# A change to a kernel

A Trainium2 kernel in Tile. Each change is traced through the code before it is run; then its result is given, and at the end why.

## The inputs

From the reference program:

~~~python
D_MODEL = 1024
BATCH = 1
SEQ = 256
DEPTH = 4
N_MIXERS = 3
N_CONV_LAYERS = (DEPTH + 2) // 3
N_LRU_LAYERS = (DEPTH + 1) // 3
N_MLA_LAYERS = DEPTH // 3
CONV_WIDTH = 3
LRU_WIDTH = 1280
LRU_BLOCKS = 10
LRU_BLOCK_W = LRU_WIDTH // LRU_BLOCKS
LRU_CONV_WIDTH = 4
LRU_C = 8.0
MLA_HEADS = 8
Q_LORA_RANK = 384
KV_LORA_RANK = 256
QK_NOPE_DIM = 128
QK_ROPE_DIM = 64
V_HEAD_DIM = 128
ROPE_THETA = 10000.0
Q_BLOCK = 128
D_FF = ((8 * D_MODEL // 3 + 255) // 256) * 256
NORM_EPS = 1e-6
DEPTH_2 = 2
GRID_W = 64
CTX_LEN = 256
N_MIXERS_2 = 2
N_ATT_LAYERS = (DEPTH_2 + 1) // 2
N_MLSTM_LAYERS = DEPTH_2 // 2
ATT_HEADS = 8
ATT_KV_HEADS = 2
ATT_GROUP = ATT_HEADS // ATT_KV_HEADS
ATT_HEAD_DIM = D_MODEL // ATT_HEADS
ROPE_PAIRS_PER_AXIS = ATT_HEAD_DIM // 4
MLSTM_HEADS = 4
MLSTM_V_DIM = D_MODEL // MLSTM_HEADS
MLSTM_QK_DIM = MLSTM_V_DIM // 2
MLSTM_CONV_W = 3
MLSTM_CHUNK = 64
D_FF_2 = 2816
N_MOD = 9
DEEPNORM_ALPHA = (2.0 * DEPTH_2) ** 0.25
LN_EPS = 1e-5
RMS_EPS = 1e-6
def setup_inputs(seed=0):
    out = dict(first_inputs(seed))
    for name, value in second_inputs(seed + 1).items():
        if name != "x":
            out[name + "_2"] = value
    return out
def setup_inputs(seed=0):
    import zlib
    import numpy as np
    out = dict(_drawn_inputs(seed))
    spreads = {}
    factors = {'lru_conv_b': 8.0,
     'lru_gate_a_b': 8.0,
     'lru_gate_x_b': 8.0,
     'mla_q_norm': 8.0,
     'mla_kv_norm': 8.0,
     'mla_qn_norm': 8.0,
     'mla_qr_norm': 8.0,
     'mla_kn_norm': 8.0,
     'mla_kr_norm': 8.0,
     'ctx_2': 5.026,
     'ada_b_2': 6.459,
     'att_q_gain_2': 25.854,
     'att_k_gain_2': 26.404,
     'ml_conv_w_2': 2.725,
     'ml_conv_b_2': 64.0,
     'ml_norm_g_2': 47.738}
    for name, (base, spread) in spreads.items():
        noise = np.random.default_rng([zlib.crc32(name.encode()), seed]).standard_normal(out[name].shape)
        drawn = base * np.exp(spread * noise) if base else spread * noise
        out[name] = __import__('jax').numpy.asarray(drawn.astype(out[name].dtype))
    for name, factor in factors.items():
        out[name] = (out[name] * factor).astype(out[name].dtype)
    return out
~~~

## The kernel

This version passes the check below. Parts that the changes do not touch are left out, as marked.

~~~python
import math
from contextlib import ExitStack, contextmanager
import numpy as np
import concourse.bass as bass
import concourse.tile as tile
from concourse import mybir
F32 = mybir.dt.float32
F32R = mybir.dt.float32r
BF16 = mybir.dt.bfloat16
I32 = mybir.dt.int32
AF = mybir.ActivationFunctionType
ALU = mybir.AluOpType
AX = mybir.AxisListType
P = 128
D = 1024
KD = 8
DFF = 2816
NCH = DFF // P
ALPHA = 4.0 ** 0.25
# ... lines 20 to 50 left out
class K:
    def __init__(self, ctx, tc, A, out, taps):
        self.ctx, self.tc, self.nc, self.A, self.out, self.taps = ctx, tc, tc.nc, A, out, taps
        self.cp = ctx.enter_context(tc.tile_pool(name="cp", bufs=1))
        self.wp = ctx.enter_context(tc.tile_pool(name="wp", bufs=1))
        self.ps = ctx.enter_context(tc.tile_pool(name="ps", bufs=1, space=bass.MemoryType.PSUM))
        dr = ctx.enter_context(tc.tile_pool(name="dr", bufs=1, space=bass.MemoryType.DRAM))
        self.mrow = [[dr.tile([72 * P], F32, name=f"mrow{l}{v}", tag=f"mrow{l}{v}") for v in range(2)] for l in range(2)]
        self.ph = None
        self.blk = None
        self.fill = []
# ... lines 62 to 67 stand in the diff
        with self.tc.tile_pool(name=name, bufs=1) as p:
            self.blk = p
            yield
    @contextmanager
    def phase(self, name):
        with self.tc.tile_pool(name=name, bufs=1) as p:
            old, self.ph = self.ph, p
            self.pool_lo = POOL_LO[name.rstrip("0123_")]
            yield
            self.ph = old
    def t(self, shape, tag, bufs=1, dt=F32):
        return self.ph.tile(shape, dt, name=tag, tag=tag, bufs=bufs)
    def b(self, shape, tag, bufs=1, dt=F32):
        return self.blk.tile(shape, dt, name=tag, tag=tag, bufs=bufs)
    def c(self, shape, tag, bufs=1, dt=F32):
        return self.cp.tile(shape, dt, name=tag, tag=tag, bufs=bufs)
    def mm_bank(self):
# ... lines 85 to 90 stand in the diff
        n = 3 * len(terms)
        i = 0
        for lh, ll, rh, rl in terms:
            for a, b in ((lh, rh), (lh, rl), (ll, rh)):
                ins = self.nc.tensor.matmul(out, a, b, start=(i == 0), stop=(i == n - 1))
                i += 1
        return ins
# ... lines 98 to 100 left out
    def pipeline(self, items, lag):
        depth = max(len(it) for it in items)
        for i in range(len(items) + lag * (depth - 1)):
            for s in range(depth):
                j = i - s * lag
                if 0 <= j < len(items) and s < len(items[j]):
                    items[j][s]()
    def rsqrt(self, src, n, scale, eps, tag):
        nc = self.nc
# ... lines 110 to 116 stand in the diff
        r = raw[:, 0 : views[1] * views[2]].rearrange("p (k c) -> p k c", c=views[2])
        n = views[2] // parts
        for i in range(parts):
            self.nc.sync.dma_start(r[:, :, i * n : (i + 1) * n], views[0][:, :, i * n : (i + 1) * n])
# ... lines 121 to 138 left out
    def b_unit(self, w, c0, parts=1):
        raw = self.load_raw((w[:, c0 : c0 + 256].rearrange("(k p) c -> p k c", p=P), KD, 256), parts)
        return [lambda j=j: self.split_w(raw[:, :, j * P : (j + 1) * P], "b") for j in range(2)]
    def a_unit(self, w, c0):
        raw = self.load_raw((w[:, c0 : c0 + 256].rearrange("(k p) c -> p k c", p=P), KD, 256))
        ts = [self.split_w(raw[:, 4 * j : 4 * j + 4, :], "b") for j in range(2)]
        return lambda k: (ts[k // 4][0][:, k % 4, :], ts[k // 4][1][:, k % 4, :])
    def rows(self, w, r, n, c0=0, c1=D, kind="a"):
        raw = self.load_raw((w[r * P : (r + n) * P, c0:c1].rearrange("(r p) c -> p r c", p=P), n, c1 - c0))
        out = []
        for j in range(n):
            hi, lo = self.split_w(raw[:, j : j + 1, :], kind)
            out.append((hi[:, 0, :], lo[:, 0, :]))
        return out
    def consts(self):
# ... lines 154 to 157 left out
        self.mhalf = self.c([P, 8], "mhalf")
        nc.vector.memset(self.mhalf, -0.5)
        self.ones = self.c([P, P], "ones")
        nc.vector.memset(self.ones, 1.0)
        rows = []
        f = lambda a: a.rearrange("a (k p) -> (a k) p", p=P)
        ff = lambda a: a.rearrange("a b (k p) -> (a b k) p", p=P)
        rows += [("mix_norm", f(A["mix_norm"]), 32), ("conv_w", ff(A["conv_w"]), 48), ("pad0", None, 48)]
        rows += [("lru_conv_w", ff(A["lru_conv_w"]), 40), ("lru_conv_b", f(A["lru_conv_b"]), 10)]
        rows += [("lru_ba", A["lru_gate_a_b"][0], 10), ("lru_bx", A["lru_gate_x_b"][0], 10)]
        rows += [("lam", f(A["lru_lambda"]), 10), ("q_norm", f(A["mla_q_norm"]), 3), ("kv_norm", f(A["mla_kv_norm"]), 2)]
        rows += [("qn", A["mla_qn_norm"], 1), ("kn", A["mla_kn_norm"], 1)]
        rows += [("ml_conv_w", ff(A["ml_conv_w_2"]), 24), ("ml_conv_b", f(A["ml_conv_b_2"]), 8), ("ml_norm_g", f(A["ml_norm_g_2"]), 8)]
        rows += [("ffn_norm", f(A["ffn_norm"]), 32), ("pad1", None, 97)]
        rows += [("ada_b", f(A["ada_b_2"]), 144), ("ln_g", ff(A["ln_g_2"]), 48), ("ln_b", ff(A["ln_b_2"]), 48)]
        rows += [("c", f(A["c_2"]), 8), ("c_ctx", A["c_ctx_2"].rearrange("(k p) -> k p", p=P), 8)]
        assert sum(n for _, _, n in rows) == 640
# ... lines 175 to 177 left out
        st = [stage[:, i] for i in range(5)]
        nc.vector.memset(st[0], 0.0)
        nc.gpsimd.memset(st[2], 0.0)
        off = 0
        later = []
        for name, view, n in rows:
            self.vidx[name] = off
            a = 0
            while a < n:
                i, r = (off + a) // P, (off + a) % P
                m = min(n - a, P - r)
                if view is not None:
                    if i == 0:
                        nc.scalar.dma_start(st[i][r : r + m, :], view[a : a + m, :])
                    else:
                        later.append((st[i][r : r + m, :], view[a : a + m, :]))
# ... lines 194 to 197 left out
        def finish(i):
            tr = self.tr_bank()
            nc.tensor.transpose(tr[:, 0:P], st[i], self.ident)
            nc.vector.tensor_copy(self.vecs[:, i * P : (i + 1) * P], tr[:, 0:P])
        finish(0)
        self.load_vecs = lambda: [nc.gpsimd.dma_start(a, b) for a, b in later]
        self.late = lambda: [finish(i) for i in (1, 2, 3, 4)]
    def vec(self, name, j=0, n=1):
# ... lines 206 to 212 stand in the diff
        for k2 in range(KD // 2):
            tr = self.tr_bank().rearrange("p (a n) -> p a n", a=2)
            for kk in range(2):
# ... lines 216 to 218 left out
            for kk in range(2):
                k = 2 * k2 + kk
                g = gain(k)
                hi = xh[:, k, 0:256]
                nc.scalar.activation(hi, tr[:, kk, :], AF.Copy, scale=g)
                nc.vector.scalar_tensor_tensor(xl[:, k, 0:256], tr[:, kk, :], g, hi.bitcast(F32), ALU.mult, ALU.subtract)
        return xh, xl
# ... lines 226 to 234 left out
        tr = self.tr_bank()
# ... lines 236 to 242 left out
    def down(self, hid, wts, tiles, evac, bank=None):
        for t in tiles:
            for f in range(2):
                dn = (bank or self.dn_bank)()
                self.mm3(
                    dn,
                    [
                        (h[0][:, t * P : (t + 1) * P], h[1][:, t * P : (t + 1) * P],
                         w[0][:, f * 512 : (f + 1) * 512], w[1][:, f * 512 : (f + 1) * 512])
                        for h, w in zip(hid, wts)
                    ],
                )
                evac(t, f, dn)
    def down_last(self, hid, wts):
        tf = [(t, f) for t in range(2) for f in range(2)]
        banks = [self.mm_bank() for _ in tf]
        for c, (h, w) in enumerate(zip(hid, wts)):
            for (t, f), bank in zip(tf, banks):
                ts, fs = slice(t * P, (t + 1) * P), slice(f * 512, (f + 1) * 512)
                for i, (a, b) in enumerate(((0, 0), (0, 1), (1, 0))):
# ... lines 263 to 270 left out
    def hid_tiles(self, bufs=4):
        return self.t([P, 512], "hh", bufs=bufs, dt=F32R), self.t([P, 512], "hl", bufs=bufs, dt=F32R)
    def run_fill(self, n):
        for i in range(n):
            if self.fill:
                load, go = self.fill.pop(0)
# ... lines 277 to 279 left out
    def proj_b(self, outs, blocks, xt, c0, c1):
        xh, xl = xt
        for k in range(KD):
            for out, (wh, wl) in zip(outs, blocks):
                for i, (a, b) in enumerate(((wh, xh), (wh, xl), (wl, xh))):
                    ins = self.nc.tensor.matmul(
                        out, a[:, k, :], b[:, k, c0:c1], start=(k == 0 and i == 0), stop=(k == KD - 1 and i == 2)
                    )
        return ins
    def ffn1(self, l, ctx=None):
        nc, A = self.nc, self.A
        wgu, wdn = A["ffn_w_gu"][l], A["ffn_w_down"][l]
        with self.phase(f"ffn{l}"):
            xh, xl = self.to_xt(self.res, lambda k: self.vec("ffn_norm", l * 8 + k))
            rs = self.rms_stats(self.res)
            pend = None
            for c0 in range(0, DFF, 512):
                n = min(512, DFF - c0)
                kt = 1024 // n
                banks = [[self.mm_bank()[:, 0:n] for _ in range(2)] for _ in range(2)]
                for kr in range(0, KD, 2 * kt):
# ... lines 301 to 306 left out
                    for ks in (0, kt):
                        for i in range(2):
                            wh, wl = self.split_w(raws[i][:, ks : ks + kt, :], "b")
                            for t in range(2):
                                ts = slice(t * P, (t + 1) * P)
                                for kk in range(kt):
                                    k = kr + ks + kk
                                    for p, (a, b) in enumerate(((xh, wh), (xh, wl), (xl, wh))):
                                        nc.tensor.matmul(
                                            banks[i][t], a[:, k, ts], b[:, kk, :],
                                            start=(k == 0 and p == 0), stop=(k == KD - 1 and p == 2),
                                        )
                wts = []
# ... lines 320 to 330 left out
                hids = []
                for b2 in range(n // 256):
# ... lines 333 to 339 left out
                    hh, hl = self.hid_tiles()
# ... lines 341 to 344 left out
                pend = (hids, wts)
# ... lines 346 to 361 left out
    def conv_layer(self, l, j):
        nc, A = self.nc, self.A
        w, wo = A["conv_w_in"][j], A["conv_w_out"][j]
        tap = lambda i, f: self.vec("conv_w", (j * 3 + i) * 8 + f)
        with self.phase(f"conv{j}"):
# ... lines 367 to 373 left out
            pend = None
            for g in range(KD // 2):
                units = [self.b_unit(w, s * D + g * 256, 2 if l == g == 0 and s == 1 else 1) for s in (1, 2, 0)]
                hh, hl = self.hid_tiles()
                wts = None
                if g == 0:
                    bk = [self.mm_bank() for _ in range(4)]
                    first = [[bk[0][:, 0:256], bk[2][:, 0:256], bk[2][:, 256:512]], [bk[1][:, 0:256], bk[3][:, 0:256], bk[3][:, 256:512]]]
# ... lines 382 to 385 left out
                for jj in range(2):
                    f = 2 * g + jj
                    if g == 0:
                        outs = first[jj]
                    else:
                        ch, bb = self.mm_bank(), self.mm_bank()
                        outs = [ch[:, 0:256], ch[:, 256:512], bb[:, 0:256]]
# ... lines 393 to 407 left out
                    if jj == 0:
                        wts = self.rows(wo, 2 * g, 2)
                    if pend and jj == 1:
                        self.down(*pend, (0, 1), self.add_res)
                pend = ([(hh[:, i * 256 : (i + 1) * 256], hl[:, i * 256 : (i + 1) * 256]) for i in range(2)], wts)
# ... lines 413 to 450 left out
    def lru_layer(self, l):
        nc, A = self.nc, self.A
        w, wo = A["lru_w_in"][0], A["lru_w_out"][0]
        W = 1280
        tap = lambda i, f: self.vec("lru_conv_w", i * 10 + f)
        with self.phase("lru"):
# ... lines 457 to 464 left out
            def gates(g):
# ... lines 466 to 481 left out
            for g in range(5):
# ... lines 483 to 485 left out
                if g == 0:
                    bank2 = self.mm_bank()
                    outs = [bank[:, 0:256], bank2[:, 0:256]]
                    self.proj_b(outs, [b() for b in blocks], xt, 0, 256)
                else:
                    outs = [bank[:, 0:256], bank[:, 256:512]]
# ... lines 492 to 503 left out
            pend = []
            for g in range(5):
# ... lines 506 to 524 left out
                hh, hl = self.hid_tiles()
                self.hilo(hh, hl, gate.rearrange("p a n -> p (a n)"))
                wts = self.rows(wo, 2 * g, 2)
# ... lines 528 to 575 left out
    def rope64(self, x, t, n, bufs=2):
# ... lines 577 to 590 left out
    def mla_layer(self, l):
        nc, A = self.nc, self.A
        wd, wq, wkv, wo = A["mla_w_down"][0], A["mla_w_uq"][0], A["mla_w_ukv"][0], A["mla_w_o"][0]
        sc = 1.0 / math.sqrt(192.0)
        i128, i64 = 128.0**-0.5, 64.0**-0.5
        with self.phase("mla"):
            xh, xl = self.to_xt(self.res, lambda k: self.vec("mix_norm", l * 8 + k))
# ... lines 598 to 653 left out
            def kv_item(q4, hp, t):
                ts = slice(t * P, (t + 1) * P)
                h0 = q4 * 4 + hp * 2
                st = {}
                def s0():
                    if q4 not in wkvs:
                        wkvs[q4] = self.rows(wkv, 0, 2, q4 * 1024, (q4 + 1) * 1024)
                    wts = wkvs[q4]
                    bank = self.mm_bank()
                    cw = slice(hp * 512, (hp + 1) * 512)
                    self.mm3(bank, [(ch[:, 3 + k, ts], cl[:, 3 + k, ts], wts[k][0][:, cw], wts[k][1][:, cw]) for k in range(2)])
# ... lines 665 to 674 left out
                    st["kn"] = kn
                def s1():
                    tr = self.tr_bank()
                    for i in range(2):
                        nc.tensor.transpose(tr[:, i * P : (i + 1) * P], st["kn"][:, i, :], self.ident)
# ... lines 680 to 683 left out
            def q_item(q4, hp, t):
                ts = slice(t * P, (t + 1) * P)
                h0 = q4 * 4 + hp * 2
                st = {}
                def s0():
                    if q4 not in wqs:
                        wqs[q4] = []
                        for k in range(3):
                            wqs[q4] += self.rows(wq, k, 1, q4 * 768, (q4 + 1) * 768)
                    wts = wqs[q4]
                    bank = self.mm_bank()[:, 0:384]
                    cw = slice(hp * 384, (hp + 1) * 384)
                    self.mm3(bank, [(ch[:, k, ts], cl[:, k, ts], wts[k][0][:, cw], wts[k][1][:, cw]) for k in range(3)])
# ... lines 697 to 712 left out
                    st["qn"], st["ro"] = qn, self.rope64(qr, t, 2, 3)
                def s1():
                    tr = self.tr_bank()
                    for i in range(2):
                        nc.tensor.transpose(tr[:, i * P : (i + 1) * P], st["qn"][:, i, :], self.ident)
                    nc.tensor.transpose(tr[:, 256:384], st["ro"].rearrange("p a b -> p (a b)"), self.ident)
# ... lines 719 to 723 left out
            def attend(h):
                hp = slice((h % 2) * 64, (h % 2) * 64 + 64)
                st = {}
                def s0():
                    for t in range(2):
                        n = (t + 1) * P
                        ts = slice(t * P, (t + 1) * P)
                        s = self.mm_bank()[:, 0:n]
                        nc.tensor.matmul(s, QT[:, h, ts], KT[:, h, 0:n], start=True, stop=False)
                        nc.tensor.matmul(s, QR[hp, h // 2, ts], krt[hp, 0:n], start=False, stop=True)
                        p = self.t([P, 256], "p", bufs=6)
                        if t:
                            nc.scalar.copy(p[:, 0:P], s[:, 0:P])
                        nc.vector.tensor_tensor(p[:, t * P : n], s[:, t * P : n], mask, ALU.add)
                        nb = self.t([P, 1], "nb", bufs=4)
                        nc.vector.tensor_reduce(nb, p[:, 0:n], AX.X, ALU.max)
                        nc.vector.tensor_scalar(nb, nb, -sc, None, ALU.mult)
                        sm = self.t([P, 1], "sm", bufs=4)
                        nc.scalar.activation(p[:, 0:n], p[:, 0:n], AF.Exp, bias=nb, scale=sc, accum_out=sm)
                        nc.vector.reciprocal(sm, sm)
                        nc.vector.tensor_scalar(p[:, 0:n], p[:, 0:n], sm, None, ALU.mult)
                        st[t] = p
                def s1():
                    pt = self.t([P, 2, 256], "pt", bufs=2)
                    for t in range(2):
                        n = (t + 1) * P
                        tr = self.tr_bank()
                        for kt in range(t + 1):
                            nc.tensor.transpose(tr[:, kt * P : (kt + 1) * P], st[t][:, kt * P : (kt + 1) * P], self.ident)
                        nc.scalar.copy(pt[:, 0 : t + 1, t * P : (t + 1) * P], tr[:, 0:n].rearrange("p (a b) -> p a b", b=P))
                    st["pt"] = pt
                def s2():
                    pt = st["pt"]
                    o = self.dn_bank()[:, 0:256]
                    nc.tensor.matmul(o, V[0][:, h, :], pt[:, 0, :], start=True, stop=False)
                    nc.tensor.matmul(o[:, P:256], V[1][:, h, :], pt[:, 1, P:256], start=False, stop=True)
                    self.hilo(oh[:, h, :], ol[:, h, :], o)
                return [s0, s1, s2]
            def out_item(g):
                def s0():
                    wts = self.rows(wo, 2 * g, 2)
                    self.down([(oh[:, 2 * g + i, :], ol[:, 2 * g + i, :]) for i in range(2)], wts, (0, 1), self.add_res)
                return [s0]
            unit(448, 64)
            unit(256, 0)
            rkv = norms((1, 2))
            unit(0, 0)
            kq = self.c([P, 2, KD, 256], "xh")
            oo = self.c([P, 2, KD, 256], "xl", dt=F32R)
            KT, QT, oh, ol = kq[:, 0], kq[:, 1], oo[:, 0], oo[:, 1]
            c_xt((3, 4))
            norms((0,))
            k_rope(rkv)
            q4t = [(q4, hp, t) for q4 in range(2) for hp in range(2) for t in range(2)]
            kv = [kv_item(*a) for a in q4t]
            qi = [q_item(*a) for a in q4t]
            at = [attend(h) for h in range(8)]
            first = kv[3][0]
            def third():
                first()
                c_xt((0, 1, 2))
            kv[3][0] = third
            items = kv[0:4] + qi[0:4]
            items += [kv[4], at[0], kv[5], kv[6], at[1], kv[7], qi[4], at[2], qi[5], qi[6], at[3], qi[7]]
            items += [at[4], out_item(0), at[5], out_item(1), at[6], at[7]]
            self.pipeline(items, 2)
            for g in (2, 3):
                out_item(g)[0]()
# ... lines 792 to 801 left out
    def ada_finish(self, l):
        nc = self.nc
        fold = self.fold.rearrange("p a b -> p (a b)")
        rows = self.c([P, 2, 512], "adaacc")
        for v in range(2):
# ... lines 807 to 817 left out
            row = rows[:, v, 0:P]
            nc.vector.tensor_copy(row[0:nk], tr[0:nk, 0:P])
            nc.sync.dma_start(self.mrow[l][v][0 : nk * P].rearrange("(k p) -> k p", p=P), row[0:nk])
    def ada_unit(self, l, u):
# ... lines 822 to 824 left out
        st = {}
# ... lines 826 to 831 left out
        def step(q):
# ... lines 833 to 838 left out
            def go(raw):
                if q == 0:
                    st["acc"] = self.c([P, 2, 512], "adaacc")
                acc = st["acc"]
                for k in range(2):
                    for v in range(both):
# ... lines 845 to 847 left out
                        elif v == 0:
# ... lines 849 to 855 left out
        return [step(q) for q in range(4)]
# ... lines 857 to 860 left out
    def ln_rows(self, l, i, factor):
        g = self.b([P, D], "lng")
        b = self.b([P, D], "lnb")
        self.bc_row(g, self.A["ln_g_2"][l, i], D)
        self.bc_row(b, self.A["ln_b_2"][l, i], D)
        if factor != 1.0:
            self.nc.scalar.mul(g, g, factor)
            self.nc.scalar.mul(b, b, factor)
        return g, b
    def ln_stats(self, t):
        nc = self.nc
        z = self.res[t]
        st = self.c([P, 2, 6], "bst", bufs=2)
        for f in range(2):
            nc.vector.bn_stats(st[:, f, :], z[:, f * 512 : (f + 1) * 512])
        mv = self.c([P, 2], "mv", bufs=2)
        nc.vector.bn_aggr(mv, st.rearrange("p a b -> p (a b)"))
        return mv, self.rsqrt(mv[:, 1:2], 1, 1.0, 1e-5, "lnr")
# ... lines 879 to 886 stand in the diff
        nc.vector.tensor_scalar(a, self.mod[l][:, v, ms * 8 : ms * 8 + 8], 1.0, None, ALU.add)
        if ln is None:
            return a, self.mod[l][:, v, msh * 8 : msh * 8 + 8]
        b = self.c([P, 8], f"modb{v}", bufs=2)
        o = (ln[0] * 3 + ln[1]) * 8
# ... lines 892 to 896 left out
    def mod_xt(self, xt, v, a, b, src=None, pool=None):
        nc = self.nc
        xh, xl = xt
        src = src or self.res[2 * v : 2 * v + 2]
        cols = slice(v * 256, (v + 1) * 256)
        for k2 in range(KD // 2):
# ... lines 903 to 917 left out
            self.hilo(xh[:, ks, cols], xl[:, ks, cols], xm)
    def residual(self, v, ln):
        nc = self.nc
        for t in (2 * v, 2 * v + 1):
            if ln is None:
                nc.scalar.mul(self.res[t], self.res[t], ALPHA)
# ... lines 924 to 929 stand in the diff
            fs = slice(f * 512, (f + 1) * 512)
            tmp = self.t([P, 516], "gtmp", bufs=3)[:, 0:512]
            nc.vector.tensor_tensor(tmp, dn, gates[t // 2][:, fs], ALU.mult)
            e = nc.vector if fast else nc.gpsimd
            e.tensor_tensor(self.res[t][:, fs], self.res[t][:, fs], tmp, ALU.add)
        return evac
    def finish(self, downs, nv, l, ln, ms, msh, nres):
        rows = self.ln_rows(*ln, ALPHA)
# ... lines 938 to 949 stand in the diff
            self.residual(0, rows)
            if nres == 2:
                self.residual(1, rows)
        return xt, late
    def ffn2(self, l, i, mg, xt, late, order, after):
        nc, A = self.nc, self.A
        wi, wo = A["ffn_w_in_2"][l, i], A["ffn_w_out_2"][l, i]
# ... lines 957 to 963 stand in the diff
            nc.scalar.activation(sl, ga[:, 0:N], AF.Silu)
            nc.vector.scalar_tensor_tensor(hd, sl, 0.5, up[:, 0:N], ALU.mult, ALU.mult)
            self.hilo(hh[:, 0:N], hl[:, 0:N], hd)
        pend = None
        with self.phase(f"ffn_{l}{i}"):
            for g in range(NCH // 2):
                c = 2 * g
                gu = self.b_unit(wi, c * P), self.b_unit(wi, DFF + c * P)
                hids, wts = [], None
                if g == 0:
                    ws = [gu[i][j]() for j in range(2) for i in range(2)]
                    banks = [self.mm_bank() for _ in range(4)]
                    for i_, v in enumerate(order):
# ... lines 977 to 980 left out
                    for j in range(2):
                        hids.append(self.hid_tiles())
                        elementwise(banks[2 * j], banks[2 * j + 1], *hids[j])
                    wts = self.rows(wo, c, 2)
                    self.gates = [self.gate_bc(l, mg, v) for v in range(nv)]
                    evac, fast = self.add_gated(self.gates), self.add_gated(self.gates, True)
                else:
                    for j in range(2):
                        bank = [self.mm_bank() for _ in range(2)]
                        for i_ in range(2):
                            self.proj_b([bank[i_][:, 0:N]], [gu[i_][j]()], xt, 0, N)
# ... lines 992 to 998 stand in the diff
                    self.stop_ahead = g == 8
                    self.run_fill(4)
# ... lines 1001 to 1010 stand in the diff
        w, wo = A["att_w_in_2"][0], A["att_w_out_2"][0]
        i128 = 128.0**-0.5
        xh, xl = xt
        with self.phase("att"):
# ... lines 1015 to 1024 left out
            def proj_item(u, t, pre=None):
                ts = slice(t * P, (t + 1) * P)
                st = {}
                def s0():
# ... lines 1029 to 1032 left out
                    bank = self.mm_bank()[:, 0:256]
                    self.mm3(bank, [(xh[:, k, ts], xl[:, k, ts], *units[u](k)) for k in range(KD)])
# ... lines 1035 to 1057 left out
                    st["qs"] = qs
                def s1():
                    dst = KT if u == 4 else QT[:, 2 * u : 2 * u + 2, :]
                    tr = self.tr_bank()
                    for i in range(2):
                        nc.tensor.transpose(tr[:, i * P : (i + 1) * P], st["qs"][:, i * P : (i + 1) * P], self.ident)
                    nc.scalar.copy(dst[:, :, ts], tr[:, 0:256].rearrange("p (a b) -> p a b", b=P))
                return [s0] if u == 5 else [s0, s1]
            ot = []
            pts = {}
            def attend(g, t, hh):
# ... lines 1069 to 1071 left out
                h = 4 * g + hh
                st = {}
                def s0():
                    s = self.mm_bank()[:, 0:n]
                    nc.tensor.matmul(s, QT[:, h, t * P : (t + 1) * P], KT[:, g, k0:512], start=True, stop=True)
                    nb = self.t([P, 1], "nb", bufs=4)
                    nc.vector.tensor_reduce(nb, s, AX.X, ALU.max)
                    nc.vector.tensor_scalar(nb, nb, -i128, None, ALU.mult)
                    p = self.t([P, 516], "gtmp", bufs=3)[:, 0:n]
                    sm = self.t([P, 1], "sm", bufs=4)
                    nc.scalar.activation(p, s, AF.Exp, bias=nb, scale=i128, accum_out=sm)
                    nc.vector.reciprocal(sm, sm)
                    nc.vector.tensor_scalar(p, p, sm, None, ALU.mult)
                    st["p"] = p
                def s1():
                    if hh == 0:
                        pts[g, t] = [self.b([P, D], n_).rearrange("p (a n) -> p a n", a=2) for n_ in ("lng", "lnb")[: nk // 2]]
                    tr = self.tr_bank()
                    for kt in range(nk):
                        nc.tensor.transpose(tr[:, kt * P : (kt + 1) * P], st["p"][:, kt * P : (kt + 1) * P], self.ident)
                    for i in range(nk // 2):
                        src = tr[:, i * 256 : (i + 1) * 256].rearrange("p (a b) -> p a b", b=P)
                        dst = pts[g, t][i][:, :, hh * P : (hh + 1) * P]
# ... lines 1095 to 1098 left out
                def s2():
                    if not ot:
                        ot.extend(self.xt())
                    oh, ol = ot
                    o = self.dn_bank()
# ... lines 1104 to 1107 left out
                        )
                    ts = slice(t * P, (t + 1) * P)
                    self.hilo(
                        oh[:, 4 * g : 4 * g + 4, ts], ol[:, 4 * g : 4 * g + 4, ts], o.rearrange("p (a b) -> p a b", b=P)
# ... lines 1112 to 1124 stand in the diff
            items += [proj_item(u, t) for u in range(4) for t in range(4)]
            self.pipeline(items, 2)
            self.gates = [self.gate_bc(0, 5, v) for v in range(2)]
            items = [attend(0, t, hh) for t in range(4) for hh in range(4)]
            outs = [out_item(g, t) for g in range(2) for t in range(4)]
            rest = [attend(1, t, hh) for t in range(4) for hh in range(4)]
            for i, it in enumerate(rest):
                items.append(it)
# ... lines 1133 to 1143 stand in the diff
        w, wo = A["ml_w_in_2"][0], A["ml_w_out_2"][0]
        i128 = 128.0**-0.5
        xh, xl = xt
        ones, ident = self.ones, self.ident
        KO = (0, 2, 3, 1)
        with self.phase("mlstm"):
# ... lines 1150 to 1154 left out
            graw = self.t([P, KD, 16], "graw")
# ... lines 1156 to 1161 left out
            def qk_block(f, blocks):
                ns = 1 if f < 4 else 2
                N = 256 * ns
                bank = self.mm_bank()
# ... lines 1166 to 1185 left out
            def gates_mm():
# ... lines 1187 to 1189 left out
                gps = self.mm_bank()
# ... lines 1191 to 1207 left out
            def cumsums():
# ... lines 1209 to 1214 left out
                for (t, d), terms in plan.items():
                    for i, (m, src) in enumerate(terms):
# ... lines 1217 to 1220 left out
                for d in range(2):
                    for i, src in enumerate((2, 3)):
# ... lines 1223 to 1231 left out
            def maxima_rows():
                out = []
                for d in range(2):
                    tr = self.tr_bank()
                    order = (0, 1, 2, 3) if d == 0 else (1, 0, 2, 3)
                    for i, t in enumerate(order):
# ... lines 1238 to 1244 left out
                    out.append(rt)
# ... lines 1246 to 1264 left out
            def v_proj(h):
                V = self.t([P, 4, 256], "V", bufs=2)
                wk = self.a_unit(w, 1024 + h * 256)
                for t in range(4):
                    ts = slice(t * P, (t + 1) * P)
                    bank = self.mm_bank()[:, 0:256]
                    self.mm3(bank, [(xh[:, k, ts], xl[:, k, ts], *wk(k)) for k in range(KD)])
                    nc.scalar.copy(V[:, t, :], bank)
                Vs[h] = V
            def o_proj(h):
                O = self.t([P, 2, 256], "O", bufs=2)
                wk = self.a_unit(w, 2048 + h * 256)
                for t in range(2):
                    ts = slice(t * P, (t + 1) * P)
                    bank = self.mm_bank()[:, 0:256]
                    self.mm3(bank, [(xh[:, k, ts], xl[:, k, ts], *wk(k)) for k in range(KD)])
                    nc.scalar.activation(O[:, t, :], bank, AF.Tanh, scale=0.5)
                Os[h] = O
            def weights(h):
                rb = []
                for d in range(2):
                    bank = self.mm_bank()
                    for i, kt in enumerate(KO):
                        nc.tensor.matmul(
                            bank[:, i * P : (i + 1) * P], R[:, kt, d, h : h + 1].broadcast_to([P, P]), ident, start=True, stop=True
                        )
                    rb.append(bank)
                whs = self.c([P, 2, 512], "adaacc")
                for t in range(2):
                    s = self.dn_bank()
                    nc.tensor.matmul(s, QT[:, h, t * P : (t + 1) * P], kts[h // 2][:, h % 2, :], start=True, stop=True)
                    den = self.t([P, 2], "den", bufs=2)
                    dg = slice(0, P) if t == 0 else slice(384, 512)
                    df, dh = 1 - t, t
                    rest = slice(P, 512) if t == 0 else slice(0, 384)
                    half = slice(0, 384) if t == 0 else slice(P, 512)
                    sw = []
                    for d in (df, dh):
                        if d == df:
                            W, allc, cols = self.t([P, 512], "wf", bufs=2), slice(0, 512), rest
                        else:
                            W, allc, cols = whs[:, t, 0:384], half, slice(P, 384)
                        o = allc.start
                        at = lambda c: W[:, c.start - o : c.stop - o]
                        nc.vector.tensor_tensor(at(dg), rb[d][:, dg], mask[:, d, :], ALU.add)
                        b = nm[:, t, d, h : h + 1]
                        nc.scalar.activation(at(cols), rb[d][:, cols], AF.Exp, bias=b)
                        nc.scalar.activation(at(dg), at(dg), AF.Exp, bias=b)
                        nc.vector.scalar_tensor_tensor(
                            W, s[:, allc], i128, W, ALU.mult, ALU.mult, accum_out=den[:, d : d + 1]
                        )
                        sw.append(W)
                    nd = self.t([P, 2], "nd", bufs=2)
                    nc.vector.tensor_scalar(nd, den, -1.0, None, ALU.mult)
                    nc.vector.tensor_tensor(den, den, nd, ALU.max)
                    nc.vector.tensor_tensor(den, den, em[:, t, :, h], ALU.max)
                    nc.vector.reciprocal(den, den)
                    pm = sw[0]
                    nc.vector.tensor_scalar(pm, pm, den[:, df : df + 1], None, ALU.mult)
                    nc.vector.scalar_tensor_tensor(
                        pm[:, half], sw[1], den[:, dh : dh + 1], pm[:, half], ALU.mult, ALU.add
                    )
                    PM[h, t] = pm
            PT = {}
            def turn(h):
                for t in range(2):
                    tr = self.tr_bank()
                    for kt in range(4):
                        nc.tensor.transpose(tr[:, kt * P : (kt + 1) * P], PM[h, t][:, kt * P : (kt + 1) * P], ident)
                    pt = self.t([P, 516], "gtmp", bufs=3)[:, 0:512]
                    nc.scalar.copy(pt, tr)
                    PT[t] = pt
            def read(h):
                for t in range(2):
                    hb = self.mm_bank()[:, 0:256]
                    for i, kt in enumerate(KO):
                        nc.tensor.matmul(hb, PT[t][:, i * P : (i + 1) * P], Vs[h][:, kt, :], start=(i == 0), stop=(i == 3))
                    st = self.t([P, 6], "hst", bufs=2)
                    nc.vector.bn_stats(st, hb)
                    mv = self.t([P, 2], "hmv", bufs=2)
                    nc.vector.bn_aggr(mv, st)
                    r = self.rsqrt(mv[:, 1:2], 1, 4.0, 4e-5, "hlr")
                    y = Y[t][:, h * 256 : (h + 1) * 256]
                    nc.vector.tensor_scalar(y, hb, mv[:, 0:1], r, ALU.subtract, ALU.mult)
                    nc.vector.scalar_tensor_tensor(y, Os[h][:, t, :], 1.0, y, ALU.add, ALU.mult)
            hids = {}
            def y_xt(h):
                hh, hl = self.hid_tiles(2)
                tr = self.tr_bank().rearrange("p (a n) -> p a n", a=2)
                for kk in range(2):
                    k = 2 * h + kk
                    for t in range(2):
                        nc.tensor.transpose(tr[:, kk, t * P : (t + 1) * P], Y[t][:, k * P : (k + 1) * P], ident)
                for kk in range(2):
                    g = self.vec("ml_norm_g", 2 * h + kk)
                    ks = slice(kk * 256, (kk + 1) * 256)
                    nc.scalar.activation(hh[:, ks], tr[:, kk, :], AF.Copy, scale=g)
                    nc.vector.scalar_tensor_tensor(hl[:, ks], tr[:, kk, :], g, hh[:, ks].bitcast(F32), ALU.mult, ALU.subtract)
                hids[h] = [(hh[:, i * 256 : (i + 1) * 256], hl[:, i * 256 : (i + 1) * 256]) for i in range(2)]
            outw = {}
            def out(h, tiles):
                if h not in outw:
                    outw[h] = self.rows(wo, 2 * h, 2)
                self.down(hids[h], outw[h], tiles, self.add_gated(self.gates, h == 3))
            units = {u: self.b_unit(w, u * 256) for u in (0, 1)}
            for f in range(4):
                qk_block(f, units[f // 2])
            late()
            gsb = gates_mm()
            units = {u: self.b_unit(w, u * 256) for u in (2, 3)}
# ... lines 1375 to 1378 left out
            cumsums()
            qk_block(7, units[3])
            rts = maxima_rows()
            v_proj(0)
            maxima_cols(rts)
            o_proj(0)
            self.gates = [self.gate_bc(1, 5, 0)]
            for h in range(4):
                weights(h)
                if h < 3:
                    v_proj(h + 1)
                else:
                    out(1, (0, 1))
                turn(h)
                if h < 3:
                    o_proj(h + 1)
                if h == 3:
                    y_xt(2)
                read(h)
                if h == 1:
                    y_xt(0)
                elif h == 2:
                    out(0, (0, 1))
                    y_xt(1)
                elif h == 3:
                    out(2, (0, 1))
                    y_xt(3)
            return after([lambda t=t: out(3, (t,)) for t in range(2)])
    def tap(self, name, tiles):
        if self.taps and name in self.taps:
            for i, t in enumerate(tiles):
                self.nc.sync.dma_start(self.taps[name][i * P : (i + 1) * P, :], self.res[t])
    def run(self):
        nc, A = self.nc, self.A
        first = []
        def ctx_xt():
# ... lines 1415 to 1417 left out
            first.append(self.xt())
            self.mod_xt(first[0], 1, *self.mod_vectors(0, 1, 0, 1), src=src, pool=self.ph)
        with self.block("b1"):
# ... lines 1421 to 1423 left out
            for l in range(4):
                if l in (0, 3):
                    self.conv_layer(l, l // 3)
                elif l == 1:
# ... lines 1428 to 1434 left out
        xt = first[0]
        with self.block("b2"):
# ... lines 1437 to 1451 left out
            self.ffn2(1, 1, 8, xt, late, (0,), self.last)
    def last(self, downs):
        nc = self.nc
        g, b = self.ln_rows(1, 2, 1.0)
        for t in range(2):
            downs[t]()
            z = self.res[t]
            mv, r = self.ln_stats(t)
            o = self.t([P, D], "out", bufs=2)
            for f in range(2):
                fs = slice(f * 512, (f + 1) * 512)
                nc.vector.scalar_tensor_tensor(o[:, fs], z[:, fs], mv[:, 0:1], g[:, fs], ALU.subtract, ALU.mult)
                nc.vector.scalar_tensor_tensor(o[:, fs], o[:, fs], r, b[:, fs], ALU.mult, ALU.add)
                nc.sync.dma_start(self.out[0, t * P : (t + 1) * P, fs], o[:, fs])
def build(tc, A, out, taps=None):
    with ExitStack() as ctx:
# ... lines 1468 to 1476 left out
def kernel(**inputs):
# ... lines 1478 to 1483 left out
    for name, a in host.items():
        arrays[f"in_{name}"] = a
        A[name] = nc.dram_tensor(f"in_{name}", a.shape, mybir.dt.from_np(a.dtype), kind="ExternalInput").ap()
# ... lines 1487 to 1491 left out
~~~

## The check

Each version is built for the chip and then run in the instruction-level simulator with its race detector on. The run must end, and the outputs must be finite and agree with the reference within bounds. A version can fail by a data race, a semaphore race, a deadlock, NaN or inf, wrong values, a read of memory that it has not written, or a refusal by the build. The simulator fills memory that was never written with NaN and refuses most reads of bytes that still belong to an earlier tile. Tile gives a tile its slot at its first write; tiles of one tag take their slots in the order in which the code first writes them, while other ready work may be reordered; a deadlock over slots is found when the kernel is built.

## Change 1, to the kernel above

~~~diff
--- before.py
+++ after.py
@@ -62,6 +62,8 @@
         self.ahead = None
         self.stop_ahead = False
         self.nlo = 0
+        self.x_t = None
+        self.turn = 0
         self.pool_lo = 4
     @contextmanager
     def block(self, name):
@@ -85,6 +87,9 @@
         return self.ps.tile([P, 512], F32, name="mm", tag="mm", bufs=4)
     def dn_bank(self):
         return self.ps.tile([P, 512], F32, name="dn", tag="dn", bufs=2)
+    def any_bank(self):
+        self.turn = (self.turn + 1) % 3
+        return self.dn_bank() if self.turn == 0 else self.mm_bank()
     def tr_bank(self):
         return self.ps.tile([P, 512], F32, name="tr", tag="tr", bufs=2)
     def mm3(self, out, terms):
@@ -110,7 +115,7 @@
         m = self.c([P, n], tag + "_m", bufs=2)
         nc.vector.tensor_scalar(m, src, scale, eps, ALU.mult, ALU.add)
         r = self.c([P, n], tag + "_r", bufs=2)
-        nc.gpsimd.tensor_tensor(r, m, self.mhalf[:, 0:n], ALU.pow)
+        self.last_pow = nc.gpsimd.tensor_tensor(r, m, self.mhalf[:, 0:n], ALU.pow)
         return r
     def load_raw(self, views, parts=1):
         raw = self.wp.tile([P, 2048], F32, name="raw", tag="raw", bufs=3)
@@ -206,7 +211,9 @@
         o = self.vidx[name] + j
         return self.vecs[:, o : o + n]
     def xt(self):
-        return self.c([P, KD, 512], "xh", dt=F32R), self.c([P, KD, 512], "xl", dt=F32R)
+        if not self.x_t:
+            self.x_t = self.c([P, KD, 512], "xh", dt=F32R), self.c([P, KD, 512], "xl", dt=F32R)
+        return self.x_t
     def to_xt(self, src, gain):
         nc = self.nc
         xh, xl = self.xt()
@@ -879,8 +886,9 @@
     def norm_tile(self, t):
         mv, r = self.ln_stats(t)
         nb = self.c([P, 1], "lnb", bufs=2)
-        self.nc.vector.tensor_scalar(nb, mv[:, 0:1], r, -1.0, ALU.mult, ALU.mult)
+        ins = self.nc.vector.tensor_scalar(nb, mv[:, 0:1], r, -1.0, ALU.mult, ALU.mult)
         self.nc.scalar.activation(self.res[t], self.res[t], AF.Identity, bias=nb, scale=r)
+        return ins, self.last_pow
     def mod_vectors(self, l, ms, msh, v, ln=None):
         nc = self.nc
         a = self.c([P, 8], f"moda{v}", bufs=2)
@@ -924,6 +932,12 @@
             else:
                 nc.gpsimd.tensor_tensor(self.res[t], self.res[t], ln[0], ALU.mult)
                 nc.gpsimd.tensor_tensor(self.res[t], self.res[t], ln[1], ALU.add)
+    @contextmanager
+    def behind(self, chain):
+        with ExitStack() as st:
+            for i in chain:
+                st.enter_context(self.tc.issue_after(i.ins))
+            yield
     def add_gated(self, gates, fast=False):
         nc = self.nc
         def evac(t, f, dn):
@@ -938,12 +952,13 @@
         xt = self.xt()
         for t in range(2):
             downs[t]()
-            self.norm_tile(t)
+            chain = self.norm_tile(t)
         a = [self.mod_vectors(l, ms, msh, v, ln) for v in range(nv)]
         self.mod_xt(xt, 0, *a[0])
-        for t in range(2, 2 * nv):
-            downs[t]()
-            self.norm_tile(t)
+        with self.behind(chain):
+            for t in range(2, 2 * nv):
+                downs[t]()
+                self.norm_tile(t)
         def late():
             if nv == 2:
                 self.mod_xt(xt, 1, *a[1])
@@ -957,7 +972,6 @@
         nv = len(order)
         N = 256 * nv
         tiles = tuple(range(2 * nv))
-        held = 2 if nv == 2 else 1
         def elementwise(ga, up, hh, hl):
             sl = self.t([P, 512], "sl", bufs=2)[:, 0:N]
             hd = self.t([P, 512], "hd", bufs=2)[:, 0:N]
@@ -992,7 +1006,8 @@
                         hids.append(self.hid_tiles())
                         elementwise(*bank, *hids[j])
                         if j == 0:
-                            self.down(*pend, tiles[:held] if g == 10 else tiles, evac)
+                            if g < 10:
+                                self.down(*pend, tiles, evac)
                             wts = self.rows(wo, c, 2)
                 prev, pend = pend, (hids, wts)
                 if g < 9:
@@ -1001,10 +1016,7 @@
                 elif g == 9 and (l, i) == (0, 1):
                     self.ada_finish(1)
             def last(t):
-                e = fast if t == 1 or nv == 1 else evac
-                if t >= held:
-                    self.down(*prev, (t,), e, self.mm_bank)
-                self.down(*pend, (t,), e, self.mm_bank)
+                self.down(prev[0] + pend[0], prev[1] + pend[1], (t,), fast if t < 2 else evac, self.any_bank)
             return after([lambda t=t: last(t) for t in tiles])
     def att_layer(self, xt, late, after):
         nc, A = self.nc, self.A
@@ -1112,13 +1124,13 @@
                     )
                 return [s0, s1, s2] if hh == 3 else [s0, s1]
             wts = {}
-            def out_item(g, t, bank=None):
+            def out_item(g, t):
                 def s0():
                     if g not in wts:
                         wts[g] = self.rows(wo, 2 * g, 2)
                     oh, ol = ot
                     hids = [(oh[:, 2 * g + j, :], ol[:, 2 * g + j, :]) for j in range(2)]
-                    self.down(hids, wts[g], (t,), self.add_gated(self.gates, g == 3 and t == 1), bank)
+                    self.down(hids, wts[g], (t,), self.add_gated(self.gates))
                 return [s0]
             items = [proj_item(4, 0), proj_item(4, 1), proj_item(5, 0), proj_item(5, 1)]
             items += [proj_item(4, 2, late), proj_item(4, 3), proj_item(5, 2), proj_item(5, 3)]
@@ -1133,11 +1145,12 @@
                 if i >= 6 and outs:
                     items.append(outs.pop(0))
             self.pipeline(items + outs, 2)
-            for t in range(2):
-                out_item(2, t)[0]()
             def last(t):
-                for g in (2, 3) if t >= 2 else (3,):
-                    out_item(g, t, self.mm_bank)[0]()
+                for g in (2, 3):
+                    if g not in wts:
+                        wts[g] = self.rows(wo, 2 * g, 2)
+                hids = [(ot[0][:, 4 + j, :], ot[1][:, 4 + j, :]) for j in range(4)]
+                self.down(hids, wts[2] + wts[3], (t,), self.add_gated(self.gates, t < 2), self.any_bank)
             return after([lambda t=t: last(t) for t in range(4)])
     def mlstm_layer(self, xt, late, after):
         nc, A = self.nc, self.A
~~~

### Trace

1. The hunks in order.
 - `__init__`: adds `x_t = None` and `turn = 0`.
 - `any_bank`: alternates PSUM tags, `mm` (4 bufs) and `dn` (2 bufs).
 - `rsqrt`: keeps the gpsimd pow instruction in `last_pow`.
 - `xt()`: allocates tags `xh` and `xl` once and returns the same pair afterwards.
 - `norm_tile`: returns two instructions.
 - `behind`: a stack of `issue_after` edges.
 - `finish`: tiles 2 and up are traced inside `behind`.
 - `ffn2`: drops `held`; at g = 10 no down is issued, and `last` joins `prev` and `pend` into one four-term group.
 - `out_item`: loses `bank` and the fast flag.
 - Attention tail: `last` makes one four-term group over g = 2, 3.

2. `any_bank`. `turn` goes 1, 2, 0, giving mm, mm, dn. Each `down` takes one bank, accumulates 3 * 4 = 12 matmuls into it and evacuates it before the next is requested. Each bank is [P, 512] fp32, or 2 KiB. The totals stay 4 + 2 + 2 = 8 banks. In `mm3`, `start` is set only at i == 0 and `stop` at i == 11. The method-local `def turn(h)` in `mlstm_layer` is a plain local and does not touch `self.turn`. No fault here.

3. `ffn2` tail. At g = 10, j = 0, `pend` is still chunk 9. Is its contribution lost when the down is skipped? After the body, `prev, pend = pend, (hids, wts)` gives prev = chunk 9 and pend = chunk 10. `last(t)` sums both for every t, two hids and two weights from each. Chunk 8 is added during g = 9. Each chunk is counted once. Hidden tiles alive are 2 + 2, matching `hid_tiles` bufs=4. Weights of two row units are alive together, as before, when `prev` was held for tiles at or above `held`. The slot count of kind "a" is in a left-out line.

4. Attention tail. `outs` covers g = 0, 1. `last` covers g = 2, 3 with `ot[0][:, 4 + j, :]`, j = 0..3, that is k = 4..7, in the same order as `wts[2] + wts[3]`. The sum over k is complete. Formerly g = 2 for t = 0, 1 was a separate evacuation; one group of four gives the same sum apart from rounding.

5. `behind`. The chain holds the vector `nb` instruction and the gpsimd pow of tile 1. Could an edge point backwards? Both were traced before the block opens, and every instruction inside is traced later, so each edge runs forward in trace order. Those two instructions do not need anything of tiles 2 or 3: `ln_stats(1)` reads `res[1]`, written by `downs[1]()`. This adds no cycle.

6. `xt()` in block b2. In attention, `xt` and `ot` are now one pair. Does `attend`'s s2 overwrite normalised input still needed? All `proj_item` entries are traced by the first `pipeline` call, ahead of the one with attends, so their matmul reads precede the `hilo` writes and are tracked as WAR. In `finish`, `mod_xt(xt, 0, ...)` writes columns 0:256 after `downs[0]` and `downs[1]` have read those columns. `downs[2]` and `downs[3]` read 256:512, and `late` writes that range afterwards. Values are right there.

7. `xt()` in block b1. Which other code claims these tags? `mla_layer` has `kq = self.c([P, 2, KD, 256], "xh")` and `oo = self.c([P, 2, KD, 256], "xl", dt=F32R)`. `self.c` uses pool `cp` with bufs=1, so tag `xh` has exactly one slot of 2*8*256*4 = 16384 bytes per partition, the size of `[P, KD, 512]` fp32. `kq` and the cached `xh` compete for that one slot.

8. Layer order by hand. l = 0 is `conv_layer`, whose opening lines are left out. l = 1 is LRU. By l = 2 at the latest, `mla_layer` runs `xh, xl = self.to_xt(self.res, ...)`, and `to_xt` calls `self.xt()`. So the cached pair exists and holds the slots, written with the gain-scaled input. Then `kq` and `oo` are allocated; their first writes come from the kv and q items and from `self.hilo(oh[:, h, :], ol[:, h, :], o)`.
 For the slot to pass to `kq`, the cached `xh` must be released. Formerly its last accessors were the projection matmuls of this layer, and the next `xt()` made a third tile that queued behind `kq`.

9. Does the cached tile have accessors after `kq`? `ffn1` opens with `xh, xl = self.to_xt(self.res, ...)`. `xt()` finds `self.x_t` set and returns the old pair, and `nc.scalar.activation(hi, tr[:, kk, :], AF.Copy, scale=g)` writes it. `ctx_xt` and all of b2 use that pair too. The conv layer at l = 3 comes after MLA in any case. No printed line clears `x_t` after MLA, and the diff adds none; the attribute is new, so the unchanged left-out lines would have no cause to name it.

10. The dependency chain. A tile's release depends on all of its accessors. The release of the cached `xh` therefore waits for the later `to_xt` writes, and for b2's uses. Those writes read transposes of `self.res`. `self.res` after MLA is produced by `out_item` through `add_res`, which reads `oh`, `ol` in `oo`. `oo` is computed from `KT`, `QT` in `kq`. The first write of `kq` needs the `xh` slot, which needs the release.
 The cycle is: `kq` first write → release of cached `xh` → later `to_xt` write → `res` after MLA → attention output → `kq`. The same cycle holds for `xl` with `oo`. With one slot, reordering other ready work cannot break it.

11. Could it show as another failure? Had the slot gone to `kq` early, the later write to the old pair would touch bytes of another tile. Slots are instead granted only after release, and a deadlock over slots is found when the kernel is built, ahead of any simulated access.

12. Weighing. Banks, the four-term sums, the tail columns and the issue edges hold. The cached `xt` pair against MLA's `kq` and `oo` on one-slot tags is certain on every schedule and is met at scheduling. The forecast is a slot deadlock at the build.

Verdict before the run: it deadlocks (chance of passing: 4 in 100).

### Result

The version deadlocked.

~~~text
DeadlockException: Deadlock detected!
Tile xh_6213 (needed by I-6340, InstActivation from kernel.py::687) is waiting for a slot of tag 'xh' (without tag= or offset=, a tile's tag is its name) of pool 'cp' (bufs=1); all of that tag's slots are held by xh_99.
Tile tr_6439 (needed by I-6440, InstMatmult from kernel.py::686) is waiting for a slot of tag 'tr' (without tag= or offset=, a tile's tag is its name) of pool 'ps' (bufs=2); all of that tag's slots are held by tr_6337, tr_6376.
Tile raw_7270 (needed by I-7271, InstDMACopy from kernel.py::125) is waiting for a slot of tag 'raw' (without tag= or offset=, a tile's tag is its name) of pool 'wp' (bufs=3); all of that tag's slots are held by raw_6761, raw_7040, raw_7130.
Tile ah_6763 (needed by I-6765, InstTensorCopy from kernel.py::139) is waiting for a slot of tag 'ah' (without tag= or offset=, a tile's tag is its name) of pool 'wp' (bufs=4); all of that tag's slots are held by ah_6566, ah_6572, ah_6747, ah_6755.
Tile qn_6546 (needed by I-6550, InstTensorScalarPtr from kernel.py::719) is waiting for a slot of tag 'qn' (without tag= or offset=, a tile's tag is its name) of pool 'mla' (bufs=3); all of that tag's slots are held by qn_6427, qn_6466, qn_6505.
Tile ro2_6552 (needed by I-6554, InstTensorTensor from kernel.py::588) is waiting for a slot of tag 'ro2' (without tag= or offset=, a tile's tag is its name) of pool 'mla' (bufs=3); all of that tag's slots are held by ro2_6433, ro2_6472, ro2_6511.
If the tiles on a line above must be live at the same time, raise bufs= for their tag or give some of them another tag.
  line 1501, in kernel: with tile.TileContext(nc, schedule_with_timeline_sim=True) as tc:
~~~

## Trying a fix

Steps 7 to 10 found it: the message's `xh_6213` is `kq`, waiting for the one `xh` slot that the cached `xh_99` holds. The repair must end the cached pair's life where MLA takes over both tags, so that `ffn1` gets a new pair behind `kq` and `oo`.

~~~diff
--- before.py
+++ after.py
@@ -776,4 +776,5 @@
             rkv = norms((1, 2))
             unit(0, 0)
+            self.x_t = None
             kq = self.c([P, 2, KD, 256], "xh")
             oo = self.c([P, 2, KD, 256], "xl", dt=F32R)
~~~

The old pair then has no user after MLA's projections, so its slots can pass to `kq` and `oo`; the next `to_xt` makes one new pair, kept through b2. No space is added. MLA's closures keep their own names for the old tiles. The remaining risk is another claim of these tags in a left-out line, or a fault in the tails or `behind` edges that the first deadlock hid. Both look less likely than a pass. Chance of passing: 86 in 100.

The patched version passed the check.

The pass confirms that the reset of `x_t` before `kq` lets the build order the program; the patched version was not run on a chip. It cures the fault and keeps one handle for the calls before MLA and another after it, giving up only a single pair across MLA. Setting `x_t` to `None` right after `oo` would do the same. The bank, tail and `behind` hunks passed together; none was tested alone.

## Why change 1 failed

The deciding rule is that a tile's release depends on all its accessors, those traced after the next claimant of its tag included. It fits the message. Before the change, each `xt()` call made a new tile, so the pair that MLA read was released after its projections, and the next `to_xt` wrote a tile that took its turn after `kq` and `oo`.

On a chip. The build stops while the instructions are being ordered, so no program exists and nothing reaches a chip.

The trace in hindsight. The forecast was right, and by the real cause; steps 7 to 10 decided it, and the pass of the patched version, which changes nothing but the life of the cached pair, bears them out. One detail of step 2 is wrong, without effect on the verdict: a `down` for one tile takes two banks, one for each `f`, and evacuates the first before it requests the second.

Step 9 relied on no left-out line clearing `x_t`; the holder `xh_99` supports that. Step 8 mentioned the left-out opening of the conv layer, but did not need it. Step 10's matching cycle for `xl` and `oo` does not appear in the message and was not run alone. Step 3 left the slot count of kind "a" open; the message gives `bufs=4` for tag `ah` of pool `wp`, which is likely that kind's high half and has room for two units of two rows.

To carry over. When a change caches a tile handle that used to be allocated at each call, list every other tile that claims its tag. Where the tag has no slot to spare for both, check whether a later use of the cached handle must wait for one of those tiles, through its results or through other slots.
